# A change to a kernel

A Trainium2 kernel in raw Bass. Each change is traced through the code before it is run; then its result is given, and at the end why.

## The inputs

From the reference program:

~~~python
D_MODEL = 1024
BATCH = 1
SEQ = 512
DEPTH = 1
D_MIX = D_MODEL
D_RG = D_MIX // 2
D_SC = D_MIX - D_RG
RG_HEADS = 8
RG_HEAD_DIM = D_RG // RG_HEADS
RG_CONV = 4
RG_C = 8.0
SC_GROUPS = 8
SC_CONV = 3
D_IN_PROJ = 2 * D_RG + 3 * D_SC
N_GROUPS = 4
EXPERTS_PER_GROUP = 8
N_EXPERTS = N_GROUPS * EXPERTS_PER_GROUP
TOP_K = 2
D_EXPERT = D_MODEL // 4
LN_EPS = 1e-5
DEEPNORM_ALPHA = (2 * DEPTH) ** 0.25
DEEPNORM_BETA = (8 * DEPTH) ** -0.25
kernel_name = "hymba_rglru_shortconv_hmoe_deepnorm"
_drawn_inputs = setup_inputs
def setup_inputs(seed: int = 0) -> dict:
    key = jax.random.key(seed)
    ks = jax.random.split(key, 24)
    f32 = jnp.float32
    nrm = lambda k, shape, scale: jax.random.normal(k, shape, f32) * scale
    x = jax.random.normal(ks[0], (BATCH, SEQ, D_MODEL), f32)
    w_in = nrm(ks[1], (D_MODEL, D_IN_PROJ), D_MODEL ** -0.5)
    rg_conv_w = nrm(ks[2], (RG_CONV, D_RG), RG_CONV ** -0.5)
    rg_conv_b = nrm(ks[3], (D_RG,), 0.02)
    rg_gate_a_w = nrm(ks[4], (RG_HEADS, RG_HEAD_DIM, RG_HEAD_DIM), RG_HEAD_DIM ** -0.5)
    rg_gate_a_b = nrm(ks[5], (D_RG,), 0.02)
    rg_gate_x_w = nrm(ks[6], (RG_HEADS, RG_HEAD_DIM, RG_HEAD_DIM), RG_HEAD_DIM ** -0.5)
    rg_gate_x_b = nrm(ks[7], (D_RG,), 0.02)
    u = jax.random.uniform(ks[8], (D_RG,), f32, 0.9, 0.999)
    sq = u ** (1.0 / RG_C)
    rg_lambda = jnp.log(sq) - jnp.log1p(-sq)
    sc_conv_w = nrm(ks[9], (SC_CONV, D_SC), SC_CONV ** -0.5)
    w_out = nrm(ks[10], (D_MIX, D_MODEL), D_MIX ** -0.5) * DEEPNORM_BETA
    ln1_g = 1.0 + nrm(ks[11], (D_MODEL,), 0.02)
    ln1_b = nrm(ks[12], (D_MODEL,), 0.02)
    router_group_w = nrm(ks[13], (D_MODEL, N_GROUPS), D_MODEL ** -0.5)
    router_group_b = nrm(ks[14], (N_GROUPS,), 0.01)
    router_expert_w = nrm(ks[15], (D_MODEL, N_EXPERTS), D_MODEL ** -0.5)
    router_expert_b = nrm(ks[16], (N_EXPERTS,), 0.01)
    exp_w_gate = nrm(ks[17], (N_EXPERTS, D_MODEL, D_EXPERT), D_MODEL ** -0.5)
    exp_w_up = nrm(ks[18], (N_EXPERTS, D_MODEL, D_EXPERT), D_MODEL ** -0.5)
    exp_w_down = nrm(ks[19], (N_EXPERTS, D_EXPERT, D_MODEL), D_EXPERT ** -0.5) * DEEPNORM_BETA
    ln2_g = 1.0 + nrm(ks[20], (D_MODEL,), 0.02)
    ln2_b = nrm(ks[21], (D_MODEL,), 0.02)
    return {"x": x, "w_in": w_in, "rg_conv_w": rg_conv_w, "rg_conv_b": rg_conv_b,
            "rg_gate_a_w": rg_gate_a_w, "rg_gate_a_b": rg_gate_a_b,
            "rg_gate_x_w": rg_gate_x_w, "rg_gate_x_b": rg_gate_x_b,
            "rg_lambda": rg_lambda, "sc_conv_w": sc_conv_w, "w_out": w_out,
            "ln1_g": ln1_g, "ln1_b": ln1_b,
            "router_group_w": router_group_w, "router_group_b": router_group_b,
            "router_expert_w": router_expert_w, "router_expert_b": router_expert_b,
            "exp_w_gate": exp_w_gate, "exp_w_up": exp_w_up, "exp_w_down": exp_w_down,
            "ln2_g": ln2_g, "ln2_b": ln2_b}
def setup_inputs(seed=0):
    import zlib
    import numpy as np
    out = dict(_drawn_inputs(seed))
    spreads = {}
    factors = {'rg_gate_a_b': 36.758,
     'rg_gate_x_b': 35.302,
     'router_group_b': 18.269,
     'router_expert_b': 8.0,
     'ln2_g': 8.72,
     'ln2_b': 8.116}
    for name, (base, spread) in spreads.items():
        noise = np.random.default_rng([zlib.crc32(name.encode()), seed]).standard_normal(out[name].shape)
        drawn = base * np.exp(spread * noise) if base else spread * noise
        out[name] = __import__('jax').numpy.asarray(drawn.astype(out[name].dtype))
    for name, factor in factors.items():
        out[name] = (out[name] * factor).astype(out[name].dtype)
    return out
~~~

## The kernel

This version passes the check below. Parts that the changes do not touch are left out, as marked.

~~~python
from contextlib import ExitStack
import concourse.bass as bass
from concourse import mybir
F32 = mybir.dt.float32
F32R = mybir.dt.float32r
BF16 = mybir.dt.bfloat16
F16 = mybir.dt.float16
U32 = mybir.dt.uint32
I32 = mybir.dt.int32
ALU = mybir.AluOpType
ACT = mybir.ActivationFunctionType
AX = mybir.AxisListType.X
P = 128
BLOCK = 64
LAID = 6
RING = LAID + 2
ROWS = 8
TOP_K = 2
RG_C = 8.0
LN_EPS = 1e-5
ALPHA = 2.0 ** 0.25
# ... lines 22 to 25 left out
WARM_UP_COUNTS = 30
WARM_UP_FIRST = 8
LOG_TERMS = 9
# ... lines 29 to 34 stand in the diff
    rg_lambda, sc_conv_w, w_out, ln1_g, ln1_b, router_group_w, router_group_b,
    router_expert_w, router_expert_b, exp_w_gate, exp_w_up, exp_w_down, ln2_g, ln2_b, out,
):
    _, T, D = x.shape
    RG_TAPS, D_RG = rg_conv_w.shape
    SC_TAPS, D_SC = sc_conv_w.shape
    N_GROUPS = router_group_w.shape[1]
    N_EXP, _, F = exp_w_gate.shape
    PER_GROUP = N_EXP // N_GROUPS
    NR = N_GROUPS + N_EXP
    TT = T // P
    KT = D // P
    CT = D_RG // P
    H = D // 2
    CHUNK = 2048
    WCOLS = CHUNK // KT
    N_IN = 5 * D_RG // WCOLS
    N_OUT = D * D // P // CHUNK
    N_CHUNKS = N_IN + N_OUT
    HL = 3
    PER_BLOCK = D_RG // WCOLS
    MAX_OVER = TOP_K * T // BLOCK
    ITEMS = N_EXP + MAX_OVER
# ... lines 58 to 60 left out
    with ExitStack() as ctx:
        base = -(-nc.sbuf_base // 64) * 64
        place = [base]
        def at(name, shape, dt, offset):
            return nc.alloc_sbuf_tensor_at(name, shape, dt, offset=offset)
# ... lines 66 to 72 left out
        ident = sb("ident", [P, P])
        tri_place = place[0]
        tri = sb("tri", [P, P], BF16)
        ones_place = place[0]
# ... lines 77 to 96 left out
        chosen_b = sb("chosen_b", [P, TT, N_EXP], BF16)
# ... lines 98 to 110 left out
        gexp = sb("gexp", [P, TT, N_GROUPS])
        gsum = sb("gsum", [P, TT])
        ptop = sb("ptop", [P, TT])
        vdiff = sb("vdiff", [P, TT])
        vexp = sb("vexp", [P, TT])
        wsum = sb("wsum", [P, TT])
        weight = sb("weight", [P, TOP_K, TT])
        iota_f = sb("iota_f", [P, 140])
        down4, up_slot_e = iota_f[:, 0:N_GROUPS], iota_f[:, 4:4 + N_EXP]
        up_slot = iota_f[:, 36:36 + BLOCK]
        x_place = iota_f[:, 100:100 + TOP_K * TT]
        y_place = iota_f[:, 108:108 + TOP_K * TT]
        half_no_row = iota_f[:, 116:117]
        up_block = iota_f[:, 120:120 + 1 + MAX_OVER]
# ... lines 125 to 131 stand in the diff
        ln_b = sb("ln_b", [P, D])
        wgu_first = at("wgu_first", [P, 2, KT, F], F32, first_place)
        wdn_first = at("wdn_first", [P, 2, D], F32, first_place + 16384)
        shared = place[0]
        xTg = [sb(f"xTg{b}", [P, 4, P]) for b in range(2)]
        hid = [sb(f"hid{b}", [P, F]) for b in range(2)]
        hidT = [sb(f"hidT{b}", [P, 2, BLOCK]) for b in range(2)]
        xg_route = [sb(f"xg{b}", [P, H]) for b in (6, 7)]
# ... lines 140 to 143 left out
        x_rows = sb("x_rows", [P, ITEMS], U32)
        y_rows = sb("y_rows", [P, ITEMS], U32)
        slot_weight = sb("slot_weight", [P, ITEMS])
# ... lines 147 to 152 left out
        ring = place[0]
        SLOT = 24576
        wgu = [at(f"wgu{s}", [P, 2, KT, F], F32, ring + s * SLOT) for s in range(LAID)]
        wdn = [at(f"wdn{s}", [P, 2, D], F32, ring + s * SLOT + 16384) for s in range(LAID)]
        spare = ring + LAID * SLOT
# ... lines 158 to 163 left out
        xg = [xg_0, xg_1, xg_2, xg_3, xg_4, xg_5, *xg_route]
# ... lines 165 to 204 left out
        par_rows = at("par_rows", [PARAMS, D_RG], F32, shared)
        iota_i = at("iota_i", [P, 148], I32, y_base + 4096)
        tanh3 = at("tanh3", [P, T], F32, y_base + 2048)
# ... lines 208 to 229 stand in the diff
        over_y_hot = at("over_y_hot", [P, NP, MAX_OVER], F16, route + 2816)
        hot_first = at("hot_first", [P, TT, BLOCK], F32, route + 2048)
        over_slot = at("over_slot", [P, NP, BLOCK], F16, wr_place)
        over_slot_b = over_slot[:, :, :].bitcast(BF16)
# ... lines 234 to 240 stand in the diff
        def sem(name):
            return ctx.enter_context(nc.semaphore(name))
# ... lines 243 to 251 left out
        dn_in = [sem(f"dn_in{s}") for s in range(RING)]
# ... lines 253 to 293 left out
        logits_summed = sem("logits_summed")
        chosen_ready = sem("chosen_ready")
        counted = sem("counted")
# ... lines 297 to 305 left out
        rows_ready = sem("rows_ready")
        gdiff_ready = sem("gdiff_ready")
        gexp_ready = sem("gexp_ready")
        dve = sem("dve_chain")
        act_chain = sem("act_chain")
        xg_zero = sem("xg_zero")
        x_gathered = [sem(f"x_gathered{b}") for b in range(ROWS)]
        y_scattered = [sem(f"y_scattered{b}") for b in range(ROWS)]
# ... lines 314 to 316 left out
        xTg_ready = sem("xTg_ready")
# ... lines 318 to 322 left out
        dn_summed = sem("dn_summed")
        y_copied = sem("y_copied")
# ... lines 325 to 330 stand in the diff
        last_hot_turned = sem("last_hot_turned")
        last_hotT_ready = sem("last_hotT_ready")
        last_y_copied = sem("last_y_copied")
        last_half_added = sem("last_half_added")
        z_summed = sem("z_summed")
# ... lines 336 to 345 left out
        row = lambda v: v.rearrange("(a n) -> a n", a=1)
# ... lines 347 to 360 left out
        def static(i):
            return isinstance(i, int)
        def dealt(rows, a):
            return rows[:, :].rearrange("p (m a j) -> p a m j", a=2, j=4)[:, a, :, :]
        def in_order(rows, h):
            return rows.rearrange("p (a m j) -> p m a j", a=2, j=4)[:, h * H // 8:(h + 1) * H // 8]
        def part_of(rows, a):
            return rows.rearrange("p (m a j) -> p a m j", a=2, j=4)[:, a]
# ... lines 369 to 399 left out
        def mains(b):
            return 16 * len(range(b, N_EXP, ROWS))
# ... lines 402 to 408 left out
        def _(sp_):
            def load_x(q):
                cols = slice(q * D // PIECES, (q + 1) * D // PIECES)
                sp_.dma_start(xres[:, :, cols], x_rows_dram[:, cols].rearrange("(t p) d -> p t d", p=P)).then_inc(x_in[q], 16)
            def load_first(q):
                ks = slice(q * KT // PIECES, (q + 1) * KT // PIECES)
                sp_.dma_start(raw[0][:, :].rearrange("p (k n) -> p k n", k=KT)[:, ks, :], w_in_chunk(0)[:, ks, :]).then_inc(raw_first[q], 16)
            def load_dn(e, s, done):
                sp_.dma_start(wdn[s][:, :, :].rearrange("p j d -> p (j d)"), dn_of(e)).then_inc(done, 16)
# ... lines 418 to 420 left out
            for c in range(1, N_CHUNKS):
                if c >= 2:
                    sp_.wait_ge(w_hi_ready, c - 1)
                    sp_.wait_ge(w_lo_ready, c - 1)
                k = KT if c < N_IN else KT // 2
                sp_.dma_start(raw[c % 2][:, :].rearrange("p (k n) -> p k n", k=k),
                              w_in_chunk(c) if c < N_IN else w_out_chunk(c)).then_inc(raw_in[c % 2], 16)
            def load_gu(e, s, done):
                sp_.dma_start(gu_place(s, 0), gu_of(exp_w_gate, e)).then_inc(done, 16)
                sp_.dma_start(gu_place(s, 1), gu_of(exp_w_up, e)).then_inc(done, 16)
# ... lines 431 to 437 stand in the diff
                load_dn(s, s, dn_in[s])
            first, second = (3 + c % HL for c in (N_IN, N_IN + 1))
            last, = {3, 4, 5} - {first, second}
            chunks_used(sp_, N_IN + 1)
            load_gu(first, first, gu_in[first])
            chunks_used(sp_, N_IN + 2)
            load_gu(second, second, gu_in[second])
            for t in range(Y3):
                sp_.wait_ge(mixed, TT + t + 1)
                load_dn(3 + t, 3 + t, dn_in[3 + t])
            sp_.wait_ge(mixed, 2 * TT)
            load_gu(last, last, gu_in[last])
            load_gu(LAID, LAID, gu_in[LAID])
            sp_.wait_ge(h1_ready, 2 * TT)
            load_dn(LAID, LAID, dn_in[LAID])
            sp_.wait_ge(h1_stored, 16 * TT)
            sp_.wait_ge(first_summed, 2)
            load_gu(LAID + 1, LAID + 1, gu_in[LAID + 1])
            def refill_gu(q):
                sp_.wait_ge(gu_summed, q - RING + 1)
                load_gu(q, slot_of(q), gu_in[slot_of(q)])
            def refill_dn(q):
                sp_.wait_ge(dn_summed, q - RING + 1)
                load_dn(q, slot_of(q), dn_in[slot_of(q)])
# ... lines 462 to 467 stand in the diff
            refill_dn(N_EXP - 2)
            sp_.wait_ge(gu_summed, LAST - RING + 1)
            for half, done in ((0, gu_in[slot_of(LAST)]), (1, last_gu_in)):
                ks = slice(half * KT // 2, (half + 1) * KT // 2)
                for which, w in enumerate((exp_w_gate, exp_w_up)):
                    src = w[LAST:LAST + 1].rearrange("a (p k) f -> p (a k) f", p=P)[:, ks, :]
                    sp_.dma_start(wgu[slot_of(LAST)][:, which, ks, :], src).then_inc(done, 16)
            refill_dn(LAST)
            def load_over(j):
                e = sp_.value_load(over_exp_i[0:1, bass.ds(j, 1)], min_val=0, max_val=N_EXP - 1)
                sp_.wait_ge(dn_summed, j + N_EXP)
                load_gu(e, 0, gu_in[0])
                load_dn(e, 0, dn_in[0])
            overflow(sp_, load_over)
            n = sp_.value_load(n_over[0:1, 0:1], min_val=0, max_val=MAX_OVER)
            sp_.wait_ge(y_scattered[0], 16 * n + mains(0))
# ... lines 484 to 490 stand in the diff
                sp_.dma_start(pair_y[u][:, :], src.rearrange("(p a) h -> p (a h)", a=2)).then_inc(pairs_in[u], 16)
            for t in range(TT - 1):
                sp_.wait_ge(out_ready_pool, t + 1)
                sp_.wait_ge(out_ready, t + 1)
                sp_.dma_start(out_rows[t * P:(t + 1) * P, :], pair_y[2 * t + 1][:, :]).then_inc(out_stored, 16)
            for h in range(2):
                sp_.wait_ge(out_ready, TT + h)
                cols = slice(h * H, (h + 1) * H)
                sp_.dma_start(out_rows[(TT - 1) * P:, cols], pair_y[2 * TT - 1][:, cols]).then_inc(out_stored, 16)
            sp_.wait_ge(out_stored, 16 * (TT + 1))
        @block.gpsimd
        def _(pool):
            pool.memset(ident[:, :], 0.0).then_inc(ident_done, 1)
# ... lines 504 to 532 left out
            pool.tensor_copy(iota_f[BLOCK:, 108:116], iota_i[BLOCK:, 140:148]).then_inc(const_done, 1)
# ... lines 534 to 539 left out
            pool.dma_start(ln_g[:, :], row(ln1_g).to_broadcast([P, D])).then_inc(ln1_in, 16)
            pool.dma_start(ln_b[:, :], row(ln1_b).to_broadcast([P, D])).then_inc(ln1_in, 16)
# ... lines 542 to 546 left out
            pool.dma_start(rbias[:, 0:N_GROUPS], row(router_group_b).to_broadcast([P, N_GROUPS])).then_inc(router_in, 16)
            pool.dma_start(rbias[:, N_GROUPS:NR], row(router_expert_b).to_broadcast([P, N_EXP])).then_inc(router_in, 16)
            pool.wait_ge(y_ready, CT)
            for j in range(CT):
                pool.memset(sc_pad[j][:, 0:SC_TAPS - 1], 0.0).then_inc(pads_zero, 1)
# ... lines 552 to 561 stand in the diff
                pool.indirect_dma_start(out=xg[b][:, :], out_offset=None, in_=h1_rows,
                                        in_offset=bass.IndirectOffsetOnAxis(ap=rows, axis=0),
                                        bounds_check=2 * T - 1, oob_is_err=False).then_inc(x_gathered[b], 16)
            def scatter(b, rows):
                pool.indirect_dma_start(out=y_pairs, out_offset=bass.IndirectOffsetOnAxis(ap=rows, axis=0),
                                        in_=xg[b][:, :], in_offset=None,
# ... lines 568 to 584 stand in the diff
                if done >= 0 and new < N_EXP:
                    pool.wait_ge(y_scattered[done % ROWS], 16 * (done // ROWS + 1))
                    gather(new % ROWS, x_rows[:, new:new + 1])
            def over_rows(j):
# ... lines 589 to 591 left out
                pool.tensor_copy(x_row_now[:, :], x_rows[:, bass.ds(i, 1)]).then_inc(pool_chain, 1)
                pool.tensor_copy(y_row_now[:, :], y_rows[:, bass.ds(i, 1)]).then_inc(pool_chain, 1)
                pool.wait_ge(pool_chain, n + 4)
                pool.wait_ge(y_scattered[0], 16 * j + mains(0))
# ... lines 596 to 602 stand in the diff
                pool.wait_ge(pool_chain, n + 6)
            overflow(pool, over_rows)
            pool.wait_ge(ln2_in, 32)
            for t in range(TT - 1):
                z = pair_y[2 * t + 1][:, 0:H]
                pool.wait_ge(normed2, t + 1)
                pool.tensor_tensor(z, z, ln2g[:, 0:H], ALU.mult).then_inc(out_scaled, 1)
                pool.wait_ge(out_scaled, t + 1)
                pool.tensor_tensor(z, z, ln2b[:, 0:H], ALU.add).then_inc(out_ready_pool, 1)
        @block.scalar
        def _(act):
# ... lines 614 to 618 left out
            def split_hi_first(q):
                act.wait_ge(raw_first[q], 16)
                act.activation(first_cols(w_hi[0], q), first_cols(raw[0], q), ACT.Copy).then_inc(w_hi_first if q < PIECES - 1 else w_hi_ready, 1)
# ... lines 622 to 684 left out
            def copy_h1T(t):
                for n in range(2):
                    act.wait_ge(h1_turned, 2 * t + n + 1)
                    if t >= 2:
                        act.wait_ge(logits_summed, t - 1)
                    act.activation(h1T[t % 2][:, 4 * n:4 * n + 4, :], psum[4 + 2 * (t % 2) + n][:, :], ACT.Copy).then_inc(h1T_ready, 1)
# ... lines 691 to 697 left out
            act.activation(gexp[:, :, :], gexp[:, :, :], ACT.Exp).then_inc(gexp_ready, 1)
            act.activation(vexp[:, :], vdiff[:, :], ACT.Exp).then_inc(gexp_ready, 1)
            def gate(i, b, lag):
# ... lines 701 to 717 stand in the diff
                act.activation(rstd[:, t:t + 1], rstd[:, t:t + 1], ACT.Sqrt).then_inc(dev2_ready, 1)
                if t < TT - 1:
                    act.wait_ge(moments2_ready, t + 1)
                    act.activation(pair_y[2 * t + 1][:, 0:H], z_of(t, 0), ACT.Identity,
                                   bias=shift[:, t:t + 1], scale=rstd[:, t:t + 1]).then_inc(normed2, 1)
        @block.tensor
        def _(pe):
# ... lines 725 to 885 left out
            def turn_first(n):
                pe.wait_ge(first_copied, n + 1)
                for j in (2 * n, 2 * n + 1):
                    rows = xg[0][:, :].rearrange("p (m j) -> p j m", j=4)[:, j, :]
# ... lines 890 to 894 left out
            def turn_x(i, b, g, lag, filled, count):
                pe.wait_ge(filled, count)
                wait_free(pe, xTg_ready, i, lag)
                for j in range(4):
                    rows = xg[g][:, :].rearrange("p (m j) -> p j m", j=4)[:, j, :]
                    mm = pe.transpose(psum[b][:, j * P:(j + 1) * P], rows, ident[:, :])
                mm.then_inc(xg_turned, 1)
            def gate_up(i, s, b, lag, loads, late=None):
                pe.wait_ge(gu_in[s], 32 * loads)
                pe.wait_ge(xTg_ready, i + 1)
                wait_free(pe, hid_ready, i, lag)
                for k in range(KT):
                    h, j = divmod(k, 4)
                    if late is not None and k == KT // 2:
                        pe.wait_ge(late, 32)
                    for which in range(2):
                        mm = pe.matmul(psum[2 + b][BLOCK * which:BLOCK * which + BLOCK, 0:F],
                                       xTg[b][:, j, h * BLOCK:(h + 1) * BLOCK], wgu[s][:, which, k, :],
                                       start=k == 0, stop=k == KT - 1)
                mm.then_inc(gu_summed, 1)
# ... lines 915 to 922 left out
            def turn_hid(i, b, lag):
                pe.wait_ge(hid_ready, i + 1)
                wait_free(pe, hidT_ready, i, lag)
                for j in range(2):
                    cols = hid[b][:, :].rearrange("p (m j) -> p j m", j=2)[:, j, :]
                    mm = pe.transpose(psum[4 + b][:, j * P:(j + 1) * P], cols, ident[:, :])
                mm.then_inc(hid_turned, 1)
            def down(i, s, b, lag, loads):
                pe.wait_ge(dn_in[s], 16 * loads)
                pe.wait_ge(hidT_ready, i + 1)
                wait_free(pe, y_copied, i, lag)
                for j in range(2):
                    for n in range(2):
# ... lines 936 to 941 stand in the diff
                down(q + r * RING, slot_of(q), q % 2, 2, loads_of(q, r))
            def pe_item(q, r):
                if q > 2 and (not static(r) or q + 1 < N_EXP):
# ... lines 945 to 956 stand in the diff
                    pe.wait_ge(first_xT_half, 1)
                    gate_up_first((0,))
                    turn_first(1).then_inc(xg_turned, 1)
                    gate_up_first((1,))
                    pe.wait_ge(xTg_ready, 1)
                    gate_up_first((2, 3)).then_inc(gu_summed, 1)
                    pe.wait_ge(hot_ready, 3)
                    sum_rows(7, 0, hot_slot, hot_y).then_inc(table_summed, 1)
# ... lines 965 to 973 left out
                if q == 2:
# ... lines 975 to 979 left out
                    sum_weights(3, 2 * MAX_OVER, hot_slot_b, hot_w)
                    sum_weights(3, 2 * MAX_OVER + N_EXP, over_slot_b, over_w).then_inc(over_summed, 1)
# ... lines 982 to 1025 stand in the diff
            chain = [0]
            def link(ins):
                chain[0] += 1
                ins.then_inc(dve, 1)
                v.wait_ge(dve, chain[0])
            def split_lo(c):
                v.wait_ge(w_hi_ready, c + 1)
                v.tensor_tensor(w_lo[c][:, :], raw[c % 2][:, :], w_hi[c][:, :], ALU.subtract).then_inc(w_lo_ready, 1)
            def step(ins):
                chain[0] += 1
                ins.then_inc(dve, 1)
            def before_last():
                v.wait_ge(dve, chain[0] - 1)
            def split_lo_first(q):
# ... lines 1040 to 1044 left out
                v.tensor_tensor(w_lo[0][:, cols], raw[0][:, cols], w_hi[0][:, cols], ALU.subtract).then_inc(w_lo_first if q < PIECES - 1 else w_lo_ready, 1)
# ... lines 1046 to 1070 left out
            def taps(dst, src, j, first, n, bias, done=None):
# ... lines 1072 to 1076 left out
                for i in range(n - 1):
                    ins = v.scalar_tensor_tensor(out=dst, in0=src(i), scalar=w(i), in1=dst, op0=ALU.mult, op1=ALU.add)
# ... lines 1079 to 1224 left out
            v.tensor_tensor(chosen_b[:, :, :], chosen[:, 0, :, :], chosen[:, 1, :, :], ALU.add).then_inc(chosen_ready, 1)
            v.tensor_tensor(gexp[:, :, :], g_logits, gmax[:, :].unsqueeze(2).to_broadcast([P, TT, N_GROUPS]), ALU.subtract).then_inc(gdiff_ready, 1)
            v.tensor_tensor(vdiff[:, :], top8[:, :, 1], top8[:, :, 0], ALU.subtract).then_inc(gdiff_ready, 1)
            pairs = lambda ap: ap.rearrange("p k t e -> p (k t) e")
            per_pair = lambda ap, n: ap.unsqueeze(2).to_broadcast([P, NP, n])
            v.tensor_tensor(hot_x[:, :, :], pairs(chosen[:, :, :, :]), per_pair(x_place, N_EXP), ALU.mult).then_inc(hot_ready, 1)
            v.wait_ge(counted, 1)
            counts = psum[0][:, 0:TT * N_EXP].rearrange("p (t e) -> p t e", t=TT).unsqueeze(1).to_broadcast([P, TOP_K, TT, N_EXP])
            totals = psum[0][:, TT * N_EXP:(TT + 1) * N_EXP]
            for t in range(TT):
                v.scalar_tensor_tensor(out=hot_first[:, t, :], in0=up_slot, scalar=psum[0][:, t * N_EXP:t * N_EXP + 1],
                                       in1=chosen_b[:, t, 0:1].to_broadcast([P, BLOCK]), op0=ALU.is_equal, op1=ALU.mult).then_inc(first_hot, 1)
            link(v.tensor_tensor(prod[:, :, :, :], counts, chosen[:, :, :, :], ALU.mult))
# ... lines 1238 to 1245 stand in the diff
                v.tensor_copy(xTg[b][:, :, :], psum[b][:, :].rearrange("p (j m) -> p j m", j=4)).then_inc(xTg_ready, 1)
            down_half = (BLOCK - 1) / (2.0 * BLOCK)
            step(v.tensor_scalar(extra[:, :], totals, 1.0 / BLOCK, -1.0 / BLOCK - down_half, ALU.mult, ALU.add))
            step(v.tensor_scalar(blk[:, :], rank[:, :], 1.0 / BLOCK, -down_half, ALU.mult, ALU.add))
            before_last()
            step(v.tensor_scalar(extra[:, :], extra[:, :], RNE, -RNE, ALU.add, ALU.add))
            before_last()
            step(v.tensor_scalar(blk[:, :], blk[:, :], RNE, -RNE, ALU.add, ALU.add))
            def copy_first(n):
                v.wait_ge(first_summed, n + 1)
                v.tensor_copy(halves_of(xg[0][:, :], n), psum[4 + n][:, 0:F].rearrange("p (m j) -> p m j", j=2)).then_inc(first_copied, 1)
            def copy_first_T(n, done):
                v.tensor_copy(xTg[0][:, 2 * n:2 * n + 2, :],
                              psum[0][:, 2 * n * P:2 * (n + 1) * P].rearrange("p (j m) -> p j m", j=2)).then_inc(done, 1)
            v.wait_ge(table_summed, 1)
            v.tensor_scalar(x_rows[:, 0:N_EXP], psum[1][:, 0:N_EXP], half_no_row, None, ALU.add).then_inc(rows_ready, 1)
# ... lines 1262 to 1278 left out
            v.tensor_scalar(y_rows[:, 0:N_EXP], psum[7][:, 0:N_EXP], half_no_row, None, ALU.add).then_inc(rows_ready, 1)
# ... lines 1280 to 1285 left out
            def find_over():
                link(v.tensor_copy(n_over[:, :], extra_sum[0:1, N_EXP - 1:N_EXP]))
                link(v.tensor_tensor(over_cmp[:, :, :], extra_sum[0:1, :].unsqueeze(1).to_broadcast([1, MAX_OVER, N_EXP]),
                                     up_block[0:1, 0:MAX_OVER].unsqueeze(2).to_broadcast([1, MAX_OVER, N_EXP]), ALU.is_le))
                link(v.tensor_reduce(over_exp[:, :], over_cmp[:, :, :], AX, ALU.add))
                link(v.tensor_copy(over_exp_i[:, :], over_exp[:, :]))
            def take_over():
# ... lines 1293 to 1312 stand in the diff
                weighted(hot_w, pairs(chosen[:, :, :, :]), N_EXP).then_inc(hot_w_ready, 1)
                weighted(over_w, over_match[:, :, :], MAX_OVER).then_inc(hot_w_ready, 1)
            def take_slot_weights():
                v.wait_ge(over_summed, 1)
                v.tensor_copy(slot_weight[:, :], psum[3][:, 2 * MAX_OVER:2 * MAX_OVER + ITEMS]).then_inc(slot_weight_ready, 1)
# ... lines 1318 to 1326 stand in the diff
                v.tensor_tensor(hid[b][0:BLOCK, :], hid[b][BLOCK:, :], psum[2 + b][BLOCK:2 * BLOCK, 0:F], ALU.mult).then_inc(hid_ready, 1)
            def copy_hidT(i, b, lag):
                v.wait_ge(hid_turned, i + 1)
                wait_free(v, dn_summed, i, lag)
                v.tensor_copy(hidT[b][:, :, :], psum[4 + b][:, 0:2 * P].rearrange("p (j m) -> p j m", j=2)[:, :, 0:BLOCK]).then_inc(hidT_ready, 1)
            def add_y(i, g, b):
                v.wait_ge(dn_summed, i + 1)
                col = slot_weight[:, i:i + 1] if static(i) else slot_weight[:, bass.ds(i, 1)]
                v.scalar_tensor_tensor(out=xg[g][:, :], in0=psum[6 + b][:, :], scalar=col, in1=xg[g][:, :],
                                       op0=ALU.mult, op1=ALU.add).then_inc(y_copied, 1)
            def add_main_y(q, r):
                add_y(q + r * RING, q % ROWS, q % 2)
            def dve_item(q, r):
                i = q + r * RING
                if q == 0:
# ... lines 1342 to 1349 stand in the diff
                    match_over()
                    return
                if q == 2:
                    take_over()
                    take_slot_weights()
# ... lines 1355 to 1362 stand in the diff
                copy_hidT(i, q % 2, 2)
# ... lines 1364 to 1373 stand in the diff
                for h in range(2):
                    v.wait_ge(z_summed, 2 * t + h + 1)
                    step(v.bn_stats(stats[:, t, h, :], z_of(t, h)))
                v.wait_ge(dve, chain[0])
                link(v.bn_aggr(moments[:, t, :], stats[:, t, :, :]))
                v.tensor_scalar(rstd[:, t:t + 1], moments[:, t, 1:2], LN_EPS * 4.0 / ALPHA ** 2, None, ALU.add).then_inc(var2_ready, 1)
# ... lines 1380 to 1387 left out
                for h in halves:
                    cols = slice(h * H, (h + 1) * H)
                    v.scalar_tensor_tensor(out=pair_y[2 * t + 1][:, cols], in0=z_of(t, h), scalar=rstd[:, t:t + 1], in1=ln2b[:, cols],
                                           op0=ALU.mult, op1=ALU.add).then_inc(out_ready, 1)
# ... lines 1392 to 1410 left out
~~~

## The check

Each version is built for the chip and then run in the instruction-level simulator with its race detector on. The run must end, and the outputs must be finite and agree with the reference within bounds. A version can fail by a data race, a semaphore race, a deadlock, NaN or inf, wrong values, a read of memory that it has not written, or a refusal by the build. The simulator fills memory that was never written with NaN and refuses most reads of bytes that still belong to an earlier tile. The race detector takes semaphore waits and drains, with what follows from them, as order. Queue order serves between TensorE's matmuls and transposes, except in the row-tile case below; on another engine it does not order a compute instruction's write after an earlier compute instruction's read, whatever the distance. It also counts as data races, when nothing orders them, two engines on one PSUM bank and 32-partition quadrant, reads included; two matmuls from different row tiles of one tiling mode into one bank and quadrant; and two Pool instructions in which different Q7 cores both read or both write the same 16 partitions, the cores being counted from each operand's start partition. A wait on an engine's compute instruction covers its earlier compute instructions. Most reads of SBUF or PSUM bytes last written under another tensor's name are refused, padding included.

## Change 1, to the kernel above

~~~diff
--- before.py
+++ after.py
@@ -29,6 +29,7 @@
 PIECES = 4
 PARTS = 3
 HOT = 2.0 ** -7
+DIRECT = (30, 31)
 LAST = 31
 def hybrid_moe_layer(
     nc, x, w_in, rg_conv_w, rg_conv_b, rg_gate_a_w, rg_gate_a_b, rg_gate_x_w, rg_gate_x_b,
@@ -125,7 +126,8 @@
         fold = at("fold", [P, BLOCK], F32, tri_place)
         w_parts = at("w_parts", [P, PARTS, TOP_K * TT], BF16, ones_place)
         w_rest = at("w_rest", [P, TOP_K * TT], F32, ones_place + 64)
-        last_rank = at("last_rank", [P, TT], F32, ones_place + 96)
+        last_rank = at("last_rank", [P, 2, TT], F32, ones_place + 96)
+        gpair = at("gpair", [P, TT, 2], F32, ones_place + 160)
         first_place = place[0]
         xres = sb("xres", [P, TT, D])
         ln_g = sb("ln_g", [P, D])
@@ -208,22 +210,23 @@
         wg = at("wg", [P, CT, 2, 64], F32, shared_y + 4096)
         bias_across = at("bias_across", [P, CT, PARAMS], F32, shared_y + 6144)
         th = [tanhs[:, j, :] for j in range(3)] + [tanh3[:, :]]
-        last_hot = at("last_hot", [P, TT, 2, BLOCK], F32, ring + SLOT)
-        last_hotT = at("last_hotT", [P, TT, P], F32, ring + SLOT + 2048)
-        last_y = at("last_y", [P, H], F32, ring + SLOT + 4096)
+        last_hot = [at(f"last_hot{n}", [P, TT, 2, BLOCK], F32, ring + SLOT + 6144 * n) for n in range(2)]
+        last_hotT = [at(f"last_hotT{n}", [P, TT, P], F32, ring + SLOT + 6144 * n + 2048) for n in range(2)]
+        last_y = [at(f"last_y{n}", [P, H], F32, ring + SLOT + 6144 * n + 4096) for n in range(2)]
         ln2g = at("ln2g", [P, D], F32, ring + SLOT + 16384)
         ln2b = at("ln2b", [P, D], F32, ring + SLOT + 20480)
         pair_y = [at(f"pair_y{u}", [P, D], F32, ring + 2 * SLOT + 4096 * u) for u in range(2 * TT)]
         NP = TOP_K * TT
-        route = shared + 7168
+        table = spare + 16384
+        route = table + 4096
         chosen = at("chosen", [P, TOP_K, TT, N_EXP], F32, route)
         prod = at("prod", [P, TOP_K, TT, N_EXP], F32, route + 1024)
         masked = at("masked", [P, TT, N_EXP], F32, route + 2048)
-        hot_slot = at("hot_slot", [P, NP, BLOCK], F16, spare + 24576)
-        hot_x = at("hot_x", [P, NP, N_EXP], F16, spare + 25600)
-        hot_y = at("hot_y", [P, NP, N_EXP], F16, spare + 26112)
+        hot_slot = at("hot_slot", [P, NP, BLOCK], F16, table)
+        hot_x = at("hot_x", [P, NP, N_EXP], F16, table + 1024)
+        hot_y = at("hot_y", [P, NP, N_EXP], F16, table + 1536)
         hot_slot_b = hot_slot[:, :, :].bitcast(BF16)
-        hot_w = at("hot_w", [P, PARTS, NP, N_EXP], BF16, spare + 26624)
+        hot_w = at("hot_w", [P, PARTS, NP, N_EXP], BF16, table + 2048)
         over_w = at("over_w", [P, PARTS, NP, MAX_OVER], BF16, route + 1024)
         over_match = at("over_match", [P, NP, MAX_OVER], F32, route + 2048)
         over_x_hot = at("over_x_hot", [P, NP, MAX_OVER], F16, route + 2560)
@@ -234,7 +237,7 @@
         over_cmp = at("over_cmp", [1, MAX_OVER, N_EXP], F16, route + 3072)
         assert wr_place + NP * BLOCK * 2 <= wr_place + KT * NR * 4
         def z_of(t, h):
-            return psum[2 * t + h][:, :]
+            return psum[((0, 2), (4, 6), (1, 3), (5, 7))[t][h]][:, :]
         h1_rows = nc.dram_tensor("h1_rows", (2 * T, H), F32, kind="Internal").ap()
         y_pairs = nc.dram_tensor("y_pairs", (2 * TOP_K * T, H), F32, kind="Internal").ap()
         psum = [ctx.enter_context(nc.psum_tensor(f"bank{b}", [P, 512], F32)) for b in range(8)]
@@ -325,6 +328,10 @@
         pool_chain = sem("pool_chain")
         pairs_in = [sem(f"pairs_in{u}") for u in range(2 * TT)]
         hot_w_ready = sem("hot_w_ready")
+        parts_ready = sem("parts_ready")
+        wsum_ready = sem("wsum_ready")
+        w_inverse = sem("w_inverse")
+        pool_w = sem("pool_w")
         slot_weight_ready = sem("slot_weight_ready")
         fold_ready = sem("fold_ready")
         last_hot_ready = sem("last_hot_ready")
@@ -431,7 +438,6 @@
             chunks_used(sp_, N_IN)
             load_gu(0, 0, gu_in[0])
             load_dn(0, 0, dn_in[0])
-            load_dn(LAID + 1, LAID + 1, dn_in[LAID + 1])
             sp_.wait_ge(y_lo_ready, KT)
             for s in range(1, 3):
                 load_gu(s, s, gu_in[s])
@@ -462,6 +468,8 @@
             refill_gu(RING)
             refill_dn(RING)
             refill_gu(RING + 1)
+            sp_.wait_ge(rows_ready, 4)
+            load_dn(LAID + 1, LAID + 1, dn_in[LAID + 1])
             for q in range(RING + 1, N_EXP - 2):
                 refill_gu(q + 1)
                 refill_dn(q)
@@ -484,7 +492,7 @@
             for b in range(1, ROWS):
                 sp_.wait_ge(y_scattered[b], mains(b))
             for u in range(2 * TT):
-                if u == 4:
+                if u == 2:
                     sp_.dma_start(ln2g[:, :], row(ln2_g).to_broadcast([P, D])).then_inc(ln2_in, 16)
                     sp_.dma_start(ln2b[:, :], row(ln2_b).to_broadcast([P, D])).then_inc(ln2_in, 16)
                 src = y_pairs[2 * u * P:2 * (u + 1) * P, :]
@@ -552,10 +560,27 @@
             for t in range(TT):
                 if t == TT - 1:
                     pool.wait_ge(mixed, 2 * TT)
-                    pool.memset(xg[3][:, :], 0.0).then_inc(xg_zero, 1)
+                    for b in (3, 7):
+                        pool.memset(xg[b][:, :], 0.0).then_inc(xg_zero, 1)
                 pool.wait_ge(h1_ready, 2 * t + 2)
                 pool.dma_start(h1_rows[2 * t * P:2 * (t + 1) * P, :].rearrange("(p a) h -> p (a h)", a=2), xres[:, t, :]).then_inc(h1_stored, 16)
-            pool.wait_ge(xg_zero, 3)
+            for b in (4, 5):
+                pool.memset(xg[b][:, :], 0.0).then_inc(xg_zero, 1)
+            pool.wait_ge(logits_summed, TT)
+            pool.memset(xg[6][:, :], 0.0).then_inc(xg_zero, 1)
+            pool_links = [0]
+            def pool_link(ins):
+                pool_links[0] += 1
+                ins.then_inc(pool_w, 1)
+                pool.wait_ge(pool_w, pool_links[0])
+            w = weight[:, :, :].rearrange("p k t -> p (k t)")
+            pool.wait_ge(counted, 1)
+            pool.wait_ge(gexp_ready, 2)
+            pool_link(pool.tensor_tensor(gpair[:, :, :], gexp[:, :, 0:2], gexp[:, :, 2:4], ALU.add))
+            pool_link(pool.tensor_tensor(gsum[:, :], gpair[:, :, 0], gpair[:, :, 1], ALU.add))
+            pool_link(pool.tensor_tensor(wsum[:, :], vexp[:, :], gsum[:, :], ALU.mult))
+            pool.tensor_tensor(wsum[:, :], wsum[:, :], gsum[:, :], ALU.add).then_inc(wsum_ready, 1)
+            pool.wait_ge(xg_zero, ROWS - 1)
             pool.wait_ge(h1_stored, 16 * TT)
             pool.wait_ge(rows_ready, 1)
             def gather(b, rows):
@@ -568,17 +593,23 @@
                                         bounds_check=2 * TOP_K * T - 1, oob_is_err=False).then_inc(y_scattered[b], 16)
             for i in range(1, 4):
                 gather(i, x_rows[:, i:i + 1])
-            pool.wait_ge(rows_ready, 4)
-            for b in range(4, ROWS):
-                pool.memset(xg[b][:, :], 0.0).then_inc(xg_zero, 1)
-            for b in range(4, ROWS):
-                pool.wait_ge(xg_zero, b)
-                gather(b, x_rows[:, b:b + 1])
+            pool.wait_ge(w_inverse, 1)
+            pool_link(pool.tensor_scalar(weight[:, 0, :], weight[:, 0, :], 2.0 / (ALPHA * HOT), None, ALU.mult))
+            pool_link(pool.tensor_tensor(weight[:, 1, :], weight[:, 0, :], vexp[:, :], ALU.mult))
+            pool_link(pool.tensor_copy(w_parts[:, 0, :], w))
+            pool_link(pool.tensor_tensor(w_rest[:, :], w, w_parts[:, 0, :], ALU.subtract))
+            pool_link(pool.tensor_copy(w_parts[:, 1, :], w_rest[:, :]))
+            pool_link(pool.tensor_tensor(w_rest[:, :], w_rest[:, :], w_parts[:, 1, :], ALU.subtract))
+            pool.tensor_copy(w_parts[:, 2, :], w_rest[:, :]).then_inc(parts_ready, 1)
+            for i in range(4, ROWS):
+                gather(i, x_rows[:, i:i + 1])
+            pool.wait_ge(rows_ready, 2)
             GATHER_LAG = 2
-            for i in range(N_EXP - 1):
-                if i == LAST - 3:
-                    pool.wait_ge(x_gathered[LAST % ROWS], mains(LAST % ROWS))
-                    scatter(LAST % ROWS, y_rows[:, LAST:LAST + 1])
+            for i in range(N_EXP - 2):
+                if i in (LAST - 4, LAST - 3):
+                    e = DIRECT[i - LAST + 4]
+                    pool.wait_ge(x_gathered[e % ROWS], mains(e % ROWS))
+                    scatter(e % ROWS, y_rows[:, e:e + 1])
                 pool.wait_ge(y_copied, i + 1)
                 scatter(i % ROWS, y_rows[:, i:i + 1])
                 done, new = i - GATHER_LAG, i - GATHER_LAG + ROWS
@@ -596,7 +627,7 @@
                 pool.tensor_tensor(held[:, :], held[:, :], held[:, :], ALU.mult).then_inc(pool_chain, 1)
                 gather(0, x_row_now[:, :])
                 pool.wait_ge(pool_chain, n + 5)
-                pool.wait_ge(y_copied, i)
+                pool.wait_ge(y_copied, i - 1)
                 pool.tensor_tensor(held[:, :], held[:, :], held[:, :], ALU.mult).then_inc(pool_chain, 1)
                 scatter(0, y_row_now[:, :])
                 pool.wait_ge(y_scattered[0], 16 * j + 16 + mains(0))
@@ -701,17 +732,22 @@
                 act.wait_ge(gu_summed, i + 1)
                 wait_free(act, hid_turned, i, lag)
                 act.activation(hid[b][BLOCK:, :], psum[2 + b][0:BLOCK, 0:F], ACT.Silu).then_inc(gated_ready, 1)
+            def copy_last(n):
+                i = DIRECT[n]
+                act.wait_ge(dn_summed, i + 1)
+                act.activation(last_y[n][:, :], psum[6 + i % 2][:, :], ACT.Copy, scale=slot_weight[:, i:i + 1]).then_inc(last_y_copied, 1)
             def act_item(q, r):
                 if static(r) and q == LAST:
-                    act.wait_ge(last_hot_turned, 1)
-                    act.activation(last_hotT[:, :, :], psum[0][:, :].rearrange("p (t n) -> p t n", t=TT), ACT.Copy).then_inc(last_hotT_ready, 1)
+                    act.wait_ge(slot_weight_ready, 1)
+                    for n in range(2):
+                        act.wait_ge(last_hot_turned, n + 1)
+                        act.activation(last_hotT[n][:, :, :], psum[n][:, :].rearrange("p (t n) -> p t n", t=TT), ACT.Copy).then_inc(last_hotT_ready, 1)
+                    copy_last(0)
                 gate(q + r * RING, q % 2, 2)
             rounds(act, act_item)
-            act.wait_ge(dn_summed, LAST + 1)
-            act.wait_ge(slot_weight_ready, 1)
-            act.activation(last_y[:, :], psum[6 + LAST % 2][:, :], ACT.Copy, scale=slot_weight[:, LAST:LAST + 1]).then_inc(last_y_copied, 1)
+            copy_last(1)
             def act_over(j):
-                gate(j + N_EXP, 0, 1)
+                gate(j + N_EXP, 1, 1)
             overflow(act, act_over)
             for t in range(TT):
                 act.wait_ge(var2_ready, t + 1)
@@ -936,6 +972,22 @@
                         mm = pe.matmul(psum[6 + b][BLOCK * n:BLOCK * n + BLOCK, :], hidT[b][:, j, :],
                                        part_of(wdn[s][:, j, :], n), start=j == 0, stop=j == 1)
                 mm.then_inc(dn_summed, 1)
+            half_added = {}
+            halves_added = [0]
+            def add_last(n, t, turn, first, done=None):
+                if turn == 1 and (0, t) in half_added:
+                    pe.wait_ge(last_half_added, half_added[n, t])
+                for h in range(2):
+                    a = h ^ turn
+                    rows = slice(BLOCK * a, BLOCK * (a + 1))
+                    mm = pe.matmul(part_of(z_of(t, h), a), last_hotT[n][rows, t, :], last_y[n][rows, h * F:(h + 1) * F], start=first and turn == 0, stop=done is not None)
+                    if done is not None:
+                        mm.then_inc(done, 1)
+                    elif turn == 0:
+                        mm.then_inc(last_half_added, 1)
+                if turn == 0:
+                    halves_added[0] += 2
+                    half_added[n, t] = halves_added[0]
             def turn_main_x(q, r):
                 turn_x(q + r * RING, q % 2, q % ROWS, 2, x_gathered[q % ROWS], gathered(q, r))
             def main_down(q, r):
@@ -945,12 +997,20 @@
                     turn_main_x(q + 1, r)
                 if static(r) and q == LAST:
                     main_down(q - 1, r)
-                    pe.wait_ge(last_hot_ready, 1)
-                    for t in range(TT):
-                        mm = pe.transpose(psum[0][:, t * P:(t + 1) * P], last_hot[:, t, :, :].rearrange("p a n -> p (a n)"), ident[:, :])
-                    mm.then_inc(last_hot_turned, 1)
+                    pe.wait_ge(xTg_ready, LAST + 1)
+                    for n in range(2):
+                        pe.wait_ge(last_hot_ready, n + 1)
+                        for t in range(TT):
+                            mm = pe.transpose(psum[n][:, t * P:(t + 1) * P], last_hot[n][:, t, :, :].rearrange("p a n -> p (a n)"), ident[:, :])
+                        mm.then_inc(last_hot_turned, 1)
                     gate_up(q, slot_of(q), q % 2, 2, loads_of(q, r), last_gu_in)
+                    pe.wait_ge(last_hotT_ready, 2)
+                    pe.wait_ge(last_y_copied, 1)
+                    add_last(0, 0, 0, True)
+                    add_last(0, 1, 0, True)
                     turn_hid(q, q % 2, 2)
+                    add_last(0, 0, 1, True)
+                    add_last(0, 1, 1, True)
                     return
                 if q == 0:
                     pe.wait_ge(gu_in[0], 32)
@@ -982,44 +1042,45 @@
                 main_down(q - 1, r)
                 turn_hid(q + r * RING, q % 2, 2)
             rounds(pe, pe_item)
-            pe.wait_ge(last_hotT_ready, 1)
             main_down(N_EXP - 1, 0)
             def pe_over(j):
                 i = j + N_EXP
                 loads = j + 1 + sum(slot_of(q) == 0 for q in range(N_EXP))
-                turn_x(i, 0, 0, 1, x_gathered[0], 16 * j + mains(0))
-                gate_up(i, 0, 0, 1, loads)
-                turn_hid(i, 0, 1)
-                down(i, 0, 0, 2, loads)
+                turn_x(i, 1, 0, 1, x_gathered[0], 16 * j + mains(0))
+                gate_up(i, 0, 1, 1, loads)
+                turn_hid(i, 1, 1)
+                pe.wait_ge(last_y_copied, 2)
+                down(i, 0, 1, 3, loads)
             overflow(pe, pe_over)
             n = pe.value_load(n_over[0:1, 0:1], min_val=0, max_val=MAX_OVER)
-            pe.wait_ge(y_copied, n + N_EXP - 1)
+            pe.wait_ge(y_copied, n + N_EXP - 2)
             pe.wait_ge(fold_ready, 1)
-            def add_pairs(t):
+            def add_pairs(t, first):
                 for u in (2 * t, 2 * t + 1):
                     pe.wait_ge(pairs_in[u], 16)
                 for h in range(2):
                     for q in range(2):
-                        pe.matmul(z_of(t, h)[BLOCK * q:BLOCK * (q + 1), :], fold[:, :], in_order(pair_y[2 * t + q][:, :], h), start=True, stop=False)
-            def add_last(t, turn):
-                if turn == 1:
-                    pe.wait_ge(last_half_added, 2 * t + 2)
-                for h in range(2):
-                    a = h ^ turn
-                    rows = slice(BLOCK * a, BLOCK * (a + 1))
-                    pe.matmul(part_of(z_of(t, h), a), last_hotT[rows, t, :], last_y[rows, h * F:(h + 1) * F],
-                              start=False, stop=turn == 1).then_inc(z_summed if turn else last_half_added, 1)
-            add_pairs(0)
-            add_pairs(1)
-            pe.wait_ge(last_y_copied, 1)
-            add_last(0, 0)
-            add_last(1, 0)
-            add_last(0, 1)
-            add_last(1, 1)
-            for t in range(2, TT):
-                add_pairs(t)
-                add_last(t, 0)
-                add_last(t, 1)
+                        mm = pe.matmul(z_of(t, h)[BLOCK * q:BLOCK * (q + 1), :], fold[:, :], in_order(pair_y[2 * t + q][:, :], h),
+                                       start=first, stop=t > 0)
+                    if t > 0:
+                        mm.then_inc(z_summed, 1)
+            add_pairs(0, False)
+            pe.wait_ge(last_y_copied, 2)
+            add_last(1, 0, 0, False)
+            add_last(1, 1, 0, False)
+            add_last(1, 0, 1, False, z_summed)
+            add_last(1, 1, 1, False)
+            add_last(0, 2, 0, True)
+            add_last(1, 2, 0, False)
+            add_pairs(1, False)
+            add_last(0, 2, 1, True)
+            add_last(1, 2, 1, False)
+            add_last(0, 3, 0, True)
+            add_pairs(2, False)
+            add_last(1, 3, 0, False)
+            add_last(0, 3, 1, True)
+            add_last(1, 3, 1, False)
+            add_pairs(3, False)
         @block.vector
         def _(dve_):
             v = dve_
@@ -1238,8 +1299,11 @@
             link(v.tensor_reduce(rank[:, :], pairs(prod[:, :, :, :]), AX, ALU.add))
             v.tensor_tensor(hot_slot[:, :, :], up_slot.unsqueeze(1).to_broadcast([P, NP, BLOCK]), per_pair(rank[:, :], BLOCK), ALU.is_equal).then_inc(hot_ready, 1)
             v.tensor_tensor(hot_y[:, :, :], pairs(chosen[:, :, :, :]), per_pair(y_place, N_EXP), ALU.mult).then_inc(hot_ready, 1)
-            step(v.scalar_tensor_tensor(out=last_rank[:, :], in0=psum[0][:, 0:TT * N_EXP].rearrange("p (t e) -> p t e", t=TT)[:, :, LAST], scalar=1.0,
-                                        in1=chosen_b[:, :, LAST], op0=ALU.add, op1=ALU.mult))
+            per_expert = psum[0][:, 0:TT * N_EXP].rearrange("p (t e) -> p e t", t=TT)
+            step(v.scalar_tensor_tensor(out=last_rank[:, :, :], in0=per_expert[:, DIRECT[0]:DIRECT[1] + 1, :], scalar=1.0,
+                                        in1=chosen_b[:, :, DIRECT[0]:DIRECT[1] + 1].rearrange("p t e -> p e t"), op0=ALU.add, op1=ALU.mult))
+            v.wait_ge(wsum_ready, 1)
+            v.reciprocal(weight[:, 0, :], wsum[:, :]).then_inc(w_inverse, 1)
             def copy_xT(i, b, lag):
                 v.wait_ge(xg_turned, i + 1)
                 wait_free(v, gu_summed, i, lag)
@@ -1293,20 +1357,8 @@
                 v.wait_ge(over_summed, 1)
                 v.tensor_scalar(x_rows[:, N_EXP:ITEMS], psum[3][:, 0:MAX_OVER], half_no_row, None, ALU.add).then_inc(rows_ready, 1)
                 v.tensor_scalar(y_rows[:, N_EXP:ITEMS], psum[3][:, MAX_OVER:2 * MAX_OVER], half_no_row, None, ALU.add).then_inc(rows_ready, 1)
-            def take_weights():
-                w = weight[:, :, :].rearrange("p k t -> p (k t)")
-                v.wait_ge(gexp_ready, 2)
-                link(v.tensor_reduce(gsum[:, :], gexp[:, :, :], AX, ALU.add))
-                link(v.tensor_scalar(wsum[:, :], vexp[:, :], 1.0, None, ALU.add))
-                link(v.tensor_tensor(wsum[:, :], wsum[:, :], gsum[:, :], ALU.mult))
-                link(v.reciprocal(weight[:, 0, :], wsum[:, :]))
-                link(v.tensor_scalar(weight[:, 0, :], weight[:, 0, :], 2.0 / (ALPHA * HOT), None, ALU.mult))
-                link(v.tensor_tensor(weight[:, 1, :], weight[:, 0, :], vexp[:, :], ALU.mult))
-                link(v.tensor_copy(w_parts[:, 0, :], w))
-                link(v.tensor_tensor(w_rest[:, :], w, w_parts[:, 0, :], ALU.subtract))
-                link(v.tensor_copy(w_parts[:, 1, :], w_rest[:, :]))
-                link(v.tensor_tensor(w_rest[:, :], w_rest[:, :], w_parts[:, 1, :], ALU.subtract))
-                link(v.tensor_copy(w_parts[:, 2, :], w_rest[:, :]))
+            def spread_weights():
+                v.wait_ge(parts_ready, 1)
                 def weighted(out, hots, n):
                     return v.tensor_tensor(out[:, :, :, :], hots.unsqueeze(1).to_broadcast([P, PARTS, NP, n]),
                                            w_parts[:, :, :].unsqueeze(3).to_broadcast([P, PARTS, NP, n]), ALU.mult)
@@ -1318,9 +1370,10 @@
                 v.tensor_tensor(fold[:, :], ident[:, 0:BLOCK], ident[:, BLOCK:P], ALU.add).then_inc(fold_ready, 1)
                 v.wait_ge(slot_weight_ready, 1)
             def find_last():
-                link(v.tensor_scalar(last_rank[:, :], last_rank[:, :], -1.0, None, ALU.add))
-                v.tensor_tensor(last_hot[:, :, :, :], up_slot.unsqueeze(1).unsqueeze(1).to_broadcast([P, TT, 2, BLOCK]),
-                                last_rank[:, :].unsqueeze(2).unsqueeze(3).to_broadcast([P, TT, 2, BLOCK]), ALU.is_equal).then_inc(last_hot_ready, 1)
+                link(v.tensor_scalar(last_rank[:, :, :], last_rank[:, :, :], -1.0, None, ALU.add))
+                for n in range(2):
+                    v.tensor_tensor(last_hot[n][:, :, :, :], up_slot.unsqueeze(1).unsqueeze(1).to_broadcast([P, TT, 2, BLOCK]),
+                                    last_rank[:, n, :].unsqueeze(2).unsqueeze(3).to_broadcast([P, TT, 2, BLOCK]), ALU.is_equal).then_inc(last_hot_ready, 1)
             def make_hid(i, b, lag):
                 v.wait_ge(gated_ready, i + 1)
                 wait_free(v, hid_turned, i, lag)
@@ -1342,8 +1395,9 @@
                     make_hid(0, 0, 2)
                     copy_hidT(0, 0, 2)
                 if q == 1:
+                    spread_weights()
+                if q == 2:
                     find_over()
-                    take_weights()
                 if not static(r) or q + 1 < N_EXP:
                     copy_xT(i + 1, (q + 1) % 2, 2)
                 if q == 0:
@@ -1355,8 +1409,6 @@
                     add_main_y(0, 0)
                 if static(r) and q == LAST - 2:
                     find_last()
-                if static(r) and q == LAST:
-                    add_main_y(q - 1, r)
                 make_hid(i, q % 2, 2)
                 if q > 1 and not (static(r) and q == LAST):
                     add_main_y(q - 1, r)
@@ -1364,10 +1416,10 @@
             rounds(v, dve_item)
             def dve_over(j):
                 i = j + N_EXP
-                copy_xT(i, 0, 1)
-                make_hid(i, 0, 1)
-                copy_hidT(i, 0, 1)
-                add_y(i, 0, 0)
+                copy_xT(i, 1, 1)
+                make_hid(i, 1, 1)
+                copy_hidT(i, 1, 1)
+                add_y(i, 0, 1)
             overflow(v, dve_over)
             v.wait_ge(ln2_in, 32)
             for t in range(TT):
~~~

### Trace

1. The diff, in order.
- `DIRECT = (30, 31)`: two experts bypass the scatter of y.
- `last_rank` grows to [P,2,TT]; `gpair` is new. `last_hot`, `last_hotT` and `last_y` become pairs, 6144 bytes apart from ring+SLOT.
- The route tables move to `table = spare + 16384`.
- `z_of` maps t to banks (0,2), (4,6), (1,3), (5,7).
- Four new semaphores. `load_dn(LAID + 1)` moves behind `rows_ready` 4. ln2 loads at u == 2.
- Pool: memsets move, weight arithmetic moves here from Vector, the scatter loop has 30 trips, and a `y_copied` count changes.
- Scalar: `copy_last` twice; overflow uses b = 1. Tensor: `add_last` is rewritten with `half_added`, calls are spread over item 31 and the tail.
- Vector: `last_rank` and `find_last` for two experts, reciprocal, `spread_weights`, no add_y for item 30.

2. `last_rank` takes 2*4*4 = 32 bytes at ones_place+96, ending at +128; `gpair` takes 32 at +160. `w_parts` is 3*8*2 = 48 bytes and `w_rest` lies at 64..96. No overlap. `last_hot[n]` is 4*2*64*4 = 2048 bytes, `last_hotT[n]` 2048, `last_y[n]` 2048: 6144 each, 12288 together, below `ln2g` at +16384. These fit.

3. Does the moved table meet the slot 7 load of wdn? Route ends near table+4096+4096, 8192 bytes from spare+16384, the size of one wdn slot. The load now waits `rows_ready` 4, whose last two increments come in `take_over`, after `over_summed`, the sum that ends the reads of `hot_w` and `over_w`. Item 7 needs that load, and `take_over` runs at q = 2, so no cycle appears.

4. `xg_zero`: the old code waited for 3 with one memset (xg[3]) just before, so two come from left-out lines. Now 3 and 7, then 4 and 5, then 6: 2 + 5 = 7 = `ROWS - 1`. The count agrees.

5. Weights on Pool: `wsum = vexp*gsum + gsum` equals the old (1+vexp)*gsum. Each link is waited on through `pool_w`; the last sum feeds `wsum_ready`, Vector's reciprocal feeds `w_inverse`, and Pool waits on it. Pool touches SBUF only: `gexp`, `vexp`, `weight`, `w_parts`. Vector's `spread_weights` waits `parts_ready`. Pool's gathers 1 to 3 wait on `rows_ready`, which Vector raises after the reciprocal without needing Pool again, so there is no cycle.

6. Counts for y: Vector now adds items 0 to 29, 30 increments. Pool scatters i = 0..29 and waits i+1, at most 30. Overflow j: Pool waits `y_copied` i-1 = j+31, which is item j's add. PE's lag of 3 waits i-2 = j+30. The tail waits n+30. All consistent. The direct scatters at i = 27 and 28 use e = 30 (buffer 6) and 31 (buffer 7); nothing adds to those.

7. Banks during item 31: gate/up uses bank 3, hid transposes 5, down 7. z(0) takes banks 0 and 2, z(1) takes 4 and 6. Bank 0 held the turned `last_hot[0]`; PE waits `last_hotT_ready` 2. Banks 2, 4 and 6 were last read for item 30; `last_y_copied` 1 follows `dn_summed` 31 and the read of bank 6, and item 30's down had waited for its hidT. Overflow uses 1, 3, 5, 7, disjoint from z(0) and z(1), and its down waits `last_y_copied` 2 for bank 7.

8. Row tiles in `add_last`: `a = h ^ turn`, `rows = slice(BLOCK * a, BLOCK * (a + 1))`, so each matmul has K = 64, M = 128 and row tile 0 or 64 according to a. Turn 0 and turn 1 write the same bank z_of(t,h) from different row tiles, in disjoint columns. The Trainium skill's PSUM page states that two TensorE writes from different row tiles of one mode into one bank and quadrant collide, and that queue order does not keep them apart. Each such pair needs a wait.

9. The wait is `pe.wait_ge(last_half_added, half_added[n, t])`. Values set by the turn 0 calls in program order: (0,0) 2, (0,1) 4, (1,0) 6, (1,1) 8, (0,2) 10, (1,2) 12, (0,3) 14, (1,3) 16. For t = 0 and 1 with n = 0, waits of 2 and 4 cover the earlier writes of the other row tile. For n = 1, waits of 6 and 8 do the same; the turn 0 calls of n = 1 follow `last_y_copied` 2, which comes after `dn_summed` 32 on PE, so after the n = 0 matmuls.

10. What of t = 3? The printed order is `add_last(0, 3, 0, True)`, `add_pairs(2, False)`, `add_last(1, 3, 0, False)`, `add_last(0, 3, 1, True)`. `add_last(1,3,0)` issues h = 0, a = 0 into bank 5 (increment 15) and h = 1, a = 1 into bank 7 (increment 16). Then `add_last(0,3,1)` waits only for `half_added[0, 3]` = 14. Its h = 0 matmul has a = 1 and writes bank 5; its h = 1 matmul has a = 0 and writes bank 7. Nothing makes increment 15 or 16 precede these. Both write all 128 partitions, so every quadrant is shared, and no instruction stands between the two calls except the wait at 14.

11. Does another wait cover it? The next wait of 16 sits in `add_last(1,3,1)`, after both matmuls of `add_last(0,3,1)`. The `pairs_in` waits lie in add_pairs(2), before increment 15. So the pair stays open. For t = 2 the same shape exists (wait 10, other write at 12), but full-height matmuls of `add_pairs(1)` lie between and may serve as order; t = 3 has no such screen.

12. z arithmetic: start only on turn 0 of the first write; the other columns find clear bits and overwrite, later ones add. `z_summed` gets 2 per t in the order 0, 1, 2, 3: 2, 4, 6, 8, which matches Vector's `2 * t + h + 1`. Values would be sound were the order kept.

13. The places other than step 10 close on counts or waits; the t = 2 order is possible but less certain. The t = 3 pair is on every schedule, in straight-line code with no overflow condition. The forecast is a data race on PSUM banks 5 and 7 between row tiles.

Verdict before the run: it fails with a data race (chance of passing: 8 in 100).

### Result

The version failed with a data race.

~~~text
PsumBankConflict: PSUM bank conflict (core 0): PE WRITE(bank1) and the earlier PE WRITE(bank1) both use PSUM bank 1, partitions 0-31, and nothing orders them: the earlier instruction is PE instruction #1925 and engine PE is only synchronized with PE instructions through #1924. PSUM collision: two Tensor Engine matmuls from different row tiles (stationary operands at SBUF partitions 0 and 64, tiling mode 64x128) write the same PSUM bank quadrant (partitions 0-127 and 0-127) without ordering. The PE array runs different row tiles of one tiling mode concurrently; on trn2 this is NRT error 1004 (PSUM_COLLISION) at 4 or more fp32 columns per matmul and silently wrong sums at 1-2 columns.
Prior Instruction I-3495 :  PE Matmult out=[dt.float32@bank1_set:[[512, 128], [8, 64], [1, 4]]] in=[dt.float32@last_y1_197_set:[[512, 64], [1, 256]], dt.float32@last_hotT1_195_set+256:[[512, 64], [1, 128]]] start_tensor_calc=False stop_tensor_calc=False tile_size=(64, 128) tile_position=(0, 0)  update:S[last_half_added]++1
Current Instruction I-3504 :  PE Matmult wait:S[last_half_added]>=10 out=[dt.float32@bank1_set+4:[[512, 128], [8, 64], [1, 4]]] in=[dt.float32@last_y0_196_set+32768:[[512, 64], [1, 256]], dt.float32@last_hotT0_194_set+33024:[[512, 64], [1, 128]]] start_tensor_calc=False stop_tensor_calc=False tile_size=(64, 128) tile_position=(64, 0) 
~~~

## Why change 1 failed

Another version passed the same check. Against the failing version:

~~~diff
--- before.py
+++ after.py
@@ -972,22 +972,20 @@
                         mm = pe.matmul(psum[6 + b][BLOCK * n:BLOCK * n + BLOCK, :], hidT[b][:, j, :],
                                        part_of(wdn[s][:, j, :], n), start=j == 0, stop=j == 1)
                 mm.then_inc(dn_summed, 1)
-            half_added = {}
             halves_added = [0]
+            halves_of_tile = {}
             def add_last(n, t, turn, first, done=None):
-                if turn == 1 and (0, t) in half_added:
-                    pe.wait_ge(last_half_added, half_added[n, t])
+                was, count = halves_of_tile.get(t, (turn, 0))
+                if was != turn:
+                    pe.wait_ge(last_half_added, count)
                 for h in range(2):
                     a = h ^ turn
                     rows = slice(BLOCK * a, BLOCK * (a + 1))
-                    mm = pe.matmul(part_of(z_of(t, h), a), last_hotT[n][rows, t, :], last_y[n][rows, h * F:(h + 1) * F], start=first and turn == 0, stop=done is not None)
-                    if done is not None:
-                        mm.then_inc(done, 1)
-                    elif turn == 0:
-                        mm.then_inc(last_half_added, 1)
-                if turn == 0:
+                    pe.matmul(part_of(z_of(t, h), a), last_hotT[n][rows, t, :], last_y[n][rows, h * F:(h + 1) * F],
+                              start=first and turn == 0, stop=done is not None).then_inc(last_half_added if done is None else done, 1)
+                if done is None:
                     halves_added[0] += 2
-                    half_added[n, t] = halves_added[0]
+                    halves_of_tile[t] = turn, halves_added[0]
             def turn_main_x(q, r):
                 turn_x(q + r * RING, q % 2, q % ROWS, 2, x_gathered[q % ROWS], gathered(q, r))
             def main_down(q, r):
~~~

Expert 30 and expert 31 now both add into `z_of(t, h)`, in turns 0 and 1 that use different row tiles because `a = h ^ turn`. `add_last` waits for `half_added[n, t]`, the count recorded for the same expert `n` only. For t = 2 the order is `add_last(0, 2, 0, True)` (count 10), `add_last(1, 2, 0, False)` (count 12), `add_pairs(1, False)`, then `add_last(0, 2, 1, True)`, which waits for 10. Its h = 0 matmul (I-3504, SBUF partition 64) writes bank 1, which I-3495 (partition 0, `last_y1`) wrote with increment 11. Nothing orders them; `add_pairs(1)` writes banks 4 and 6 and gives no order to the detector.

The rule, from the check's text, the message and the skill's PSUM page: TensorE queue order does not cover different row tiles of one tiling mode in one bank and quadrant.

The repair keeps the latest turn and count per t in `halves_of_tile` and waits for that count when the turn changes, so the wait covers both experts. It is a cure, not a silencing. The skill page names error 1004 at four or more fp32 columns, so a chip is at risk; not run. Physical overlap is likelier for t = 3, where the two calls are adjacent, than for the reported pair, which other matmuls separate.

The trace in hindsight. Step 10 decided it: a wait for the same expert's count does not cover the other expert's turn 0. It applied this to t = 3; the message reports t = 2 first.

Step 11 is false in saying of t = 2 that the matmuls of `add_pairs(1)` "may serve as order": I-3495 and I-3504 in bank 1 are unordered although they stand between, and the wait there is for 10 while the prior write is increment 11. Step 13 is false in saying that "The places other than step 10 close on counts or waits": the t = 2 pair is open too, in banks 1 and 3. Its race on banks 5 and 7 is in the code, but the run stopped earlier, at bank 1.

The second fault named, t = 3, is absent from the passing version, which there waits for the latest count. Step 4's two earlier `xg_zero` increments and step 6's lag formula rested on left-out lines; the passing version supports both.

To carry over. When a second contributor joins row-tiled accumulation into a PSUM bank and quadrant, check that a wait or an explicit drain orders each switch of row tile in one tiling mode after the latest write from the other tile by any contributor, and do not count unrelated matmuls between them as order.
